# Placement and staged copying of the T1 and T3 split inputs in the paired up-projection, with reordered input splits in the first pair window

A Trainium2 kernel in raw Bass, reviewed for correctness before it was run.

## The reference

~~~python
import jax, jax.numpy as jnp
from jax import lax
import numpy as np
D_MODEL = 1024
BATCH = 1
SEQ = 512
DEPTH = 2
DEC_BATCH = 8
DEC_SEQ = 4
PAST_LEN = 4096
PAGE_SIZE = 128
MIX_WIDTH = D_MODEL
H_GLA = 4
DV_GLA = (MIX_WIDTH // 2) // H_GLA
DK_GLA = DV_GLA // 2
GATE_RANK = 16
GATE_TEMP = 16.0
H_RET = 4
DK_RET = (MIX_WIDTH // 2) // H_RET
DV_RET = DK_RET
D_FF = ((8 * D_MODEL // 3 + 127) // 128) * 128
CHUNK = 64
ROPE_BASE = 10000.0
EPS = 1e-6
PROJ_SIZES = (H_GLA * DK_GLA, H_GLA * DK_GLA, H_GLA * DV_GLA, H_GLA * DV_GLA, GATE_RANK,
              H_RET * DK_RET, H_RET * DK_RET, H_RET * DV_RET, H_RET * DV_RET)
PROJ_COLS = sum(PROJ_SIZES)
kernel_name = "hymba_gla_retnet_macaron_step"
def rmsnorm(x, g):
    xf = x.astype(jnp.float32)
    y = xf * lax.rsqrt(jnp.mean(xf * xf, axis=-1, keepdims=True) + EPS)
    return (y * g.astype(jnp.float32)).astype(x.dtype)
def swiglu(x, w_gu, w_down):
    gate, up = jnp.split(x @ w_gu, 2, axis=-1)
    return (jax.nn.silu(gate) * up) @ w_down
def head_rmsnorm(o, g, dtype):
    B, T, H, dv = o.shape
    y = o * lax.rsqrt(jnp.mean(o * o, axis=-1, keepdims=True) + EPS)
    return (y.reshape(B, T, H * dv) * g.astype(jnp.float32)).astype(dtype)
def rotary(x, pos):
    half = x.shape[-1] // 2
    inv_freq = ROPE_BASE ** (-jnp.arange(half, dtype=jnp.float32) / half)
    ang = pos[:, None] * inv_freq[None, :]
    cos = jnp.cos(ang)[None, :, None, :]
    sin = jnp.sin(ang)[None, :, None, :]
    x1, x2 = x[..., :half], x[..., half:]
    return jnp.concatenate([x1 * cos - x2 * sin, x1 * sin + x2 * cos], axis=-1)
def to_chunks(x):
    B, T, H, d = x.shape
    n = -(-T // CHUNK)
    x = jnp.pad(x, ((0, 0), (0, n * CHUNK - T), (0, 0), (0, 0)))
    return x.reshape(B, n, CHUNK, H, d).transpose(1, 0, 3, 2, 4)
def from_chunks(o, T):
    n, B, H, C, d = o.shape
    return o.transpose(1, 0, 3, 2, 4).reshape(B, n * C, H, d)[:, :T]
def causal_mask():
    return jnp.tril(jnp.ones((CHUNK, CHUNK), dtype=bool))
def gla_chunk(S, inp):
    q, k, v, lg = inp
    b = jnp.cumsum(lg, axis=2)
    o_inter = jnp.einsum('bhtk,bhkv->bhtv', q * jnp.exp(b), S)
    diff = b[:, :, :, None, :] - b[:, :, None, :, :]
    decay = jnp.exp(jnp.where(causal_mask()[:, :, None], diff, -jnp.inf))
    A = jnp.einsum('bhtk,bhsk,bhtsk->bhts', q, k, decay)
    o = o_inter + jnp.einsum('bhts,bhsv->bhtv', A, v)
    b_last = b[:, :, -1:, :]
    S_new = jnp.exp(b_last[:, :, 0, :])[..., None] * S + jnp.einsum('bhsk,bhsv->bhkv', k * jnp.exp(b_last - b), v)
    return S_new, o
def ret_chunk(S, inp):
    q, k, v, lg = inp
    b = jnp.cumsum(lg[..., 0], axis=2)
    o_inter = jnp.exp(b)[..., None] * jnp.einsum('bhtk,bhkv->bhtv', q, S)
    D = jnp.exp(jnp.where(causal_mask(), b[:, :, :, None] - b[:, :, None, :], -jnp.inf))
    A = jnp.einsum('bhtk,bhsk->bhts', q, k) * D
    o = o_inter + jnp.einsum('bhts,bhsv->bhtv', A, v)
    b_last = b[:, :, -1:]
    S_new = jnp.exp(b_last[:, :, 0])[..., None, None] * S + jnp.einsum('bhsk,bhsv->bhkv', k * jnp.exp(b_last - b)[..., None], v)
    return S_new, o
def chunked_scan(step, S0, q, k, v, lg):
    T = q.shape[1]
    xs = tuple(to_chunks(a.astype(jnp.float32)) for a in (q, k, v, lg))
    S, o = lax.scan(step, S0.astype(jnp.float32), xs)
    return from_chunks(o, T), S
def mixer(h, pos, w_in, w_a2, b_a, gn_gla, gn_ret, w_out, s_gla, s_ret):
    B, T, _ = h.shape
    proj = h @ w_in
    offs, acc = [], 0
    for s in PROJ_SIZES[:-1]:
        acc += s
        offs.append(acc)
    q_a, k_a, v_a, g_a, a_lo, q_r, k_r, v_r, g_r = jnp.split(proj, offs, axis=-1)
    qa = q_a.reshape(B, T, H_GLA, DK_GLA) * (DK_GLA ** -0.5)
    ka = k_a.reshape(B, T, H_GLA, DK_GLA)
    va = v_a.reshape(B, T, H_GLA, DV_GLA)
    lg_a = jax.nn.log_sigmoid((a_lo @ w_a2 + b_a).astype(jnp.float32)).reshape(B, T, H_GLA, DK_GLA) / GATE_TEMP
    o_a, S_a = chunked_scan(gla_chunk, s_gla, qa, ka, va, lg_a)
    o_a = head_rmsnorm(o_a, gn_gla, h.dtype) * jax.nn.silu(g_a)
    qr = rotary(q_r.reshape(B, T, H_RET, DK_RET).astype(jnp.float32), pos)
    kr = rotary(k_r.reshape(B, T, H_RET, DK_RET).astype(jnp.float32), pos) * (DK_RET ** -0.5)
    vr = v_r.reshape(B, T, H_RET, DV_RET)
    log_gamma = jnp.log1p(-jnp.exp2(-5.0 - jnp.arange(H_RET, dtype=jnp.float32)))
    lg_r = jnp.broadcast_to(log_gamma[None, None, :, None], (B, T, H_RET, 1))
    o_r, S_r = chunked_scan(ret_chunk, s_ret, qr, kr, vr, lg_r)
    o_r = head_rmsnorm(o_r, gn_ret, h.dtype) * jax.nn.silu(g_r)
    out = jnp.concatenate([o_a, o_r], axis=-1) @ w_out
    return out, S_a.astype(s_gla.dtype), S_r.astype(s_ret.dtype)
def trunk(x, pos, s_gla, s_ret, norm_g, w1_gu, w1_down, w2_gu, w2_down,
          w_in, w_a2, b_a, gn_gla, gn_ret, w_out):
    new_gla, new_ret = [], []
    for l in range(DEPTH):
        n = norm_g[l]
        x = x + 0.5 * rmsnorm(swiglu(rmsnorm(x, n[0]), w1_gu[l], w1_down[l]), n[1])
        m, S_a, S_r = mixer(rmsnorm(x, n[2]), pos, w_in[l], w_a2[l], b_a[l], gn_gla[l], gn_ret[l], w_out[l],
                            s_gla[l], s_ret[l])
        x = x + rmsnorm(m, n[3])
        x = x + 0.5 * rmsnorm(swiglu(rmsnorm(x, n[4]), w2_gu[l], w2_down[l]), n[5])
        new_gla.append(S_a)
        new_ret.append(S_r)
    return x, jnp.stack(new_gla), jnp.stack(new_ret)
def setup_inputs(seed: int = 0) -> dict:
    key = jax.random.key(seed)
    ks = jax.random.split(key, 16)
    f = jnp.float32
    nrm = lambda k, shape, s: jax.random.normal(k, shape, f) * s
    return {
        "x_prompt": nrm(ks[0], (BATCH, SEQ, D_MODEL), 1.0),
        "x_sample": nrm(ks[1], (DEC_BATCH, DEC_SEQ, D_MODEL), 1.0),
        "state_gla": nrm(ks[2], (DEPTH, DEC_BATCH, H_GLA, DK_GLA, DV_GLA), 2.0),
        "state_ret": nrm(ks[3], (DEPTH, DEC_BATCH, H_RET, DK_RET, DV_RET), 2.0),
        "norm_g": 1.0 + nrm(ks[4], (DEPTH, 6, D_MODEL), 0.05),
        "w1_gu": nrm(ks[5], (DEPTH, D_MODEL, 2 * D_FF), D_MODEL ** -0.5),
        "w1_down": nrm(ks[6], (DEPTH, D_FF, D_MODEL), D_FF ** -0.5),
        "w2_gu": nrm(ks[7], (DEPTH, D_MODEL, 2 * D_FF), D_MODEL ** -0.5),
        "w2_down": nrm(ks[8], (DEPTH, D_FF, D_MODEL), D_FF ** -0.5),
        "w_in": nrm(ks[9], (DEPTH, D_MODEL, PROJ_COLS), D_MODEL ** -0.5),
        "w_a2": nrm(ks[10], (DEPTH, GATE_RANK, H_GLA * DK_GLA), GATE_RANK ** -0.5),
        "b_a": nrm(ks[11], (DEPTH, H_GLA * DK_GLA), 0.1),
        "gn_gla": 1.0 + nrm(ks[12], (DEPTH, H_GLA * DV_GLA), 0.05),
        "gn_ret": 1.0 + nrm(ks[13], (DEPTH, H_RET * DV_RET), 0.05),
        "w_out": nrm(ks[14], (DEPTH, MIX_WIDTH, D_MODEL), MIX_WIDTH ** -0.5),
    }
def reference(x_prompt, x_sample, state_gla, state_ret, norm_g, w1_gu, w1_down, w2_gu, w2_down,
              w_in, w_a2, b_a, gn_gla, gn_ret, w_out):
    params = (norm_g, w1_gu, w1_down, w2_gu, w2_down, w_in, w_a2, b_a, gn_gla, gn_ret, w_out)
    B, T, _ = x_prompt.shape
    zero_gla = jnp.zeros((DEPTH, B, H_GLA, DK_GLA, DV_GLA), x_prompt.dtype)
    zero_ret = jnp.zeros((DEPTH, B, H_RET, DK_RET, DV_RET), x_prompt.dtype)
    pos_p = jnp.arange(T, dtype=jnp.float32)
    y_prompt, gla_p, ret_p = trunk(x_prompt, pos_p, zero_gla, zero_ret, *params)
    Ts = x_sample.shape[1]
    pos_s = PAST_LEN + jnp.arange(Ts, dtype=jnp.float32)
    y_sample, gla_s, ret_s = trunk(x_sample, pos_s, state_gla, state_ret, *params)
    return (y_prompt, y_sample, gla_p, ret_p, gla_s, ret_s)
_drawn_inputs = setup_inputs
def setup_inputs(seed=0):
    import zlib
    import numpy as np
    out = dict(_drawn_inputs(seed))
    spreads = {}
    factors = {}
    for name, (base, spread) in spreads.items():
        noise = np.random.default_rng([zlib.crc32(name.encode()), seed]).standard_normal(out[name].shape)
        drawn = base * np.exp(spread * noise) if base else spread * noise
        out[name] = __import__('jax').numpy.asarray(drawn.astype(out[name].dtype))
    for name, factor in factors.items():
        out[name] = (out[name] * factor).astype(out[name].dtype)
    return out
~~~

## The kernel before

This version passed the check below.

Parts that the change does not touch are left out, as marked.

~~~python
from contextlib import ExitStack
import concourse.bass as bass
from concourse import mybir
F32 = mybir.dt.float32
F32R = mybir.dt.float32r
U8 = mybir.dt.uint8
ALU = mybir.AluOpType
ACT = mybir.ActivationFunctionType
AX = mybir.AxisListType
P = 128
EPS = 1e-6
LN_EXP = "natural_log_exp_and_others"
GATE_TEMP = 16.0
SPLIT_SLOTS = 4
UNITS = 4
UNIT_KT = 8
CH = 128
LEVELS = (64, 32, 16, 8, 4, 2, 1)
PLAIN_GROUPS = 3
TERM_INPUTS = (4, 5, 6, 0, 1, 2, 3)
C_ORDER = ("c11", "u2", "u3", "u4_c22", "c12", "c21")
class Signal:
    def __init__(self, sem, per_layer):
        self.sem, self.per = sem, per_layer
    def at(self, l, i):
        return l * self.per + (i + 1)
def const_layout(HR, T, TS, NS):
# ... lines 28 to 34 left out
def trunk_kernel(nc, x_prompt, x_sample, state_gla, state_ret, norm_g, w1_gu, w1_down, w2_gu, w2_down,
                 w_in, w_a2, b_a, gn_gla, gn_ret, w_out, consts, masks,
                 y_prompt, y_sample, gla_p, ret_p, gla_s, ret_s, gammas):
    DEPTH, NS, HG, DKG, DV = state_gla.shape
    HR, DKR = state_ret.shape[2:4]
    TP, D = x_prompt.shape[1:]
    DS = x_sample.shape[1]
    TS = NS * DS
    T = TP + TS
    HALF = T // 2
    TA = 2 * CH
    TOK = (slice(0, TA), slice(TA, T))
    KD = D // P
    KP = KD // 2
    FF = w1_down.shape[1]
    KF = FF // P
    GR = w_a2.shape[1]
    NCH = TP // CH
    HA = HG + HR
    QT = HG * DKG // P
    NN = norm_g.shape[1]
    DOWN_KT = [(KF + UNITS - 1 - u) // UNITS for u in range(UNITS)]
    FULL_KT = [KD] * UNITS
    HELD_UNITS = (0, 1, 2)
    HELD = sum(DOWN_KT[u] for u in HELD_UNITS)
    cc, _ = const_layout(HR, T, TS, NS)
    V_GLA = DEPTH * NN * KD
    V_RET = V_GLA + DEPTH * HG
    V_BA = V_RET + DEPTH * HR
    NV = V_BA + DEPTH * QT
    GLA_V = 2 * HG * DKG
    GLA_G = GLA_V + HG * DV
    A_LO = GLA_G + HG * DV
    RET_Q = A_LO + GR
    RET_K = RET_Q + HR * DKR
    RET_V = RET_K + HR * DKR
    RET_G = RET_V + HR * DV
    IN_GROUPS = (("qk_a", 0), ("q_r", RET_Q), ("k_r", RET_K), ("v_a", GLA_V), ("v_r", RET_V),
                 ("g_a", GLA_G), ("g_r", RET_G))
    NIN = 1 + UNITS * len(IN_GROUPS)
    DOWN_GROUPS, OUT_GROUPS = KD, KD // UNITS
    UP = (0, PLAIN_GROUPS + DOWN_GROUPS + len(IN_GROUPS) + OUT_GROUPS)
    DOWN = (UP[0] + PLAIN_GROUPS, UP[1] + PLAIN_GROUPS)
    WIN = DOWN[0] + DOWN_GROUPS
    WOUT = WIN + len(IN_GROUPS)
    GROUPS = DOWN[1] + DOWN_GROUPS
    NL = len(LEVELS)
    TILE0 = 2 * PLAIN_GROUPS
    NPAIR = KF - TILE0
    TH = T // 2
    KH = KD // 2
    NTERM = len(TERM_INPUTS)
    FIRST_HIGH = 4
    LATE = (NTERM - FIRST_HIGH) * KH
    AWAY0, AWAY1 = KF - LATE, KF - 1
    NAWAY = AWAY1 - AWAY0
    assert NPAIR % 2 == 0 and LATE == 12
    SCAN_SLOT = 5
    STEPS = ["q", "k"] + list(range(NL))
    STEP_SLOTS = [6, 8, 10, 12, 14, 15, 16, 17, 18, 19]
    DIFF_SLOT = dict(zip(STEP_SLOTS, STEPS))
    PROD_SLOT = dict(zip(STEP_SLOTS[1:], STEPS))
    SCORE_SLOT = {t + 1: s for t, s in PROD_SLOT.items() if s not in ("q", "k")}
    SCORE_SLOT.update({21: NL, 22: NL + 1})
    TAKE_SLOT = {t + 1: n for t, n in SCORE_SLOT.items()}
    DIAG_SLOT = STEP_SLOTS[-1] + 1
    ROT0 = 1 + UNITS
    V_LAST = 5 * UNITS
    G0 = V_LAST + 1
    S = NCH
    QUADS = P // TS
    KR, KG = HR * P, QT * P
    IN_ORDER = (1, 2, 3, 0) + tuple(range(4, NIN))
    IN_BANK = [6, 0, 2, 4] + [2 * (t % 2) for t in range(4, NIN)]
    IN_SLOT_STEPS = {23: ("turn", 0), 24: ("scores", 0), 25: ("out", 0), 26: ("turn", 1)}
    HALF_STEPS = {"out": ("squares", "root"), "scores": ("scores", "state")}
    TURN_BANKS = ((4, 5, 6, 7), (5, 6, 7, 3))
    WARM_UP, AHEAD_OF_6 = 7, 4
    STATS_AT, SUMS_AT = (2, 2, 4), 3
    assert NCH == 4
    BANK0 = (4, 4, 0, 4, 0)
    BACK_BANKS = ((2, 3), (5, 7), (1, 3), (5, 7))
    BACK_S_AT, SAMPLE_BANK = 6, 2
    DELTAS_BEHIND = {1: (0, 1), 2: (2, 3), 3: (4,), 4: (5, 6), 5: (7,)}
    UPDATE_ORDER = tuple(range(HG, HA)) + tuple(range(HG))
    with ExitStack() as ctx:
        def sb(name, shape, dt=F32):
            return ctx.enter_context(nc.sbuf_tensor(name, shape, dt))
        def sem(name):
            return ctx.enter_context(nc.semaphore(name))
        def sig(name, per_layer):
            return Signal(sem(name), per_layer)
        def overlay(*tensors):
            out = []
            with ExitStack() as place:
                for name, shape, dt in tensors:
                    out.append(place.enter_context(nc.sbuf_tensor(name, shape, dt)))
# ... lines 132 to 137 left out
        cst = sb("cst", [P, TAB0])
        late_hi, late_lo = overlay(("late_hi", [P, 2, KH, P], F32R), ("late_lo", [P, 3, KH, P], F32R))
        tab = sb("tab", [P, consts.shape[1] - TAB0])
        msk = sb("msk", [P, masks.shape[1]], U8)
        rstd_pre = sb("rstd_pre", [P, T])
        acc = sb("acc", [P, T])
        low_away, = overlay(("low_away", [P, T], F32R))
        sq = sb("sq", [P, 2, T])
        tmp = sb("tmp", [P, 2, T])
        vecs = sb("vecs", [P, NV])
        chunk_decay = sb("chunk_decay", [P, QT, NCH + NS])
        last_hi, = overlay(("last_hi", [P, KH, P], F32R))
        s_gla = sb("s_gla", [P, 2, 2, QT, DV])
        a_raw = sb("a_raw", [P, KD, GR])
        a_w = sb("a_w", [P, KD, 2 * GR], F32R)
        xs_hi, xs_lo = overlay(("xs_hi", [P, KD, T], F32R), ("xs_lo", [P, KD, T], F32R))
        y, = overlay(("y", [P, KD, T], F32))
        _, held = overlay(("ahead_of_held", [P, KD * T], F32), ("held", [P, HELD, 2, P], F32R))
        ret_state, gla_state, v_gla_s, v_split, k_split = overlay(
            ("ret_state", [P, HR, NS, DV], F32), ("gla_state", [P, QT, NS, DV], F32),
            ("v_gla_s", [TS, HG, P], F32), ("v_split", [P, HA, P], F32R),
            ("k_split", [P, HR * P + QT * P], F32R))
        _, v_spread, k_spread = overlay(
            ("ahead_of_spread", [P, (HR + QT) * NS * DV + HG * P], F32), ("v_spread", [P, HA, P], F32),
            ("k_spread", [P, HR + QT, P], F32))
        xb, = overlay(("xb", [P, NTERM, 2, KH, TH], F32R))
        sb("xs_place", [P, 2 * KD * T])
        h_lo, h_hi = overlay(("h_lo", [P, KF, T], F32R), ("h_hi", [P, KF, T], F32R))
        _, t_2 = overlay(("ahead_of_t_2", [P, (LATE + TILE0) * T], F32), ("t_2", [P, KH, TH], F32))
        _, xn = overlay(("ahead_of_xn", [P, (KF + 9) * T], F32), ("xn", [P, 4, KH, TH], F32))
        _, first_t1 = overlay(("ahead_of_first_t1", [P, (KF + 17) * T], F32), ("first_t1", [P, 2, KH, TH], F32R))
        _, first_t3_hi = overlay(("ahead_of_first_t3", [P, (KF - 2) * T], F32), ("first_t3_hi", [P, KH, TH], F32R))
        _, first_t3_lo = overlay(("ahead_of_first_t3_lo", [P, (KF + 7) * T], F32), ("first_t3_lo", [P, KH, TH], F32R))
        x_tok, vec_rows, mask_rows = overlay(("x_tok", [P, NCH + 1, D], F32), ("vec_rows", [P, P], F32),
                                             ("mask_rows", [P, masks.shape[1]], F32))
        y_tok, = overlay(("y_tok", [P, NCH + 1, D], F32))
        (qk_a, b_cum, e_buf, k_lvl, _, q_dec, k_dec, v_t, g_t, q_r, k_r, a_gla, a_gla_s, a_ret_s,
         w_a2_sb) = overlay(
            ("qk_a", [P, 2 * QT, T], F32), ("b_cum", [P, QT, T], F32), ("e_buf", [P, QT, T], F32),
            ("k_lvl", [P, QT, T], F32), ("spare", [P, QT, HALF], F32),
            ("q_dec", [P, QT, T], F32),
            ("k_dec", [P, QT, T], F32),
            ("v_t", [P, HA, T], F32),
            ("g_t", [P, HA, T], F32),
            ("q_r", [P, HR, T], F32), ("k_r", [P, HR, T], F32),
            ("a_gla", [P, 2, NCH, 2, CH], F32),
            ("a_gla_s", [TS, 2, 2, TS], F32), ("a_ret_s", [TS, HR, TS], F32),
            ("w_a2_sb", [2 * GR, QT * P], F32))
        v_tok, k_tok, a_ret, s_ret, o_tok, rms, v_ret_s = overlay(
            ("v_tok", [P, 2, HA, P], F32),
            ("k_tok", [P, HR * P + QT * P], F32),
            ("a_ret", [P, HR, CH], F32),
            ("s_ret", [P, 2, HR, DV], F32),
            ("o_tok", [P, HA, P], F32), ("rms", [P, 2, HA], F32), ("v_ret_s", [TS, HR, P], F32))
        v_rows, = overlay(("v_rows", [P, 2, HA, P], F32R))
        _, y_out, o_lo, o_hi = overlay(("ahead_of_v_t", [P, 7 * QT * T + QT * HALF], F32), ("y_out", [P, KD, T], F32),
                                       ("o_lo", [P, HA, T], F32R), ("o_hi", [P, HA, T], F32R))
        assert KD == HA == 2 * HR
        _, x_sq = overlay(("ahead_of_g_t", [P, (7 * QT + HA) * T + QT * HALF], F32), ("x_sq", [P, KD, T], F32))
        _, q_lvl = overlay(("ahead_of_g_t2", [P, (7 * QT + HA) * T + QT * HALF], F32), ("q_lvl", [P, QT, HALF], F32))
        _, w_third = overlay(("ahead_of_a_gla", [P, (7 * QT + 2 * HA + 2 * HR) * T + QT * HALF], F32),
                             ("w_third", [P, UNIT_KT, 2, P], F32R))
        _, w_fourth = overlay(("ahead_of_fourth", [P, 7 * QT * T + QT * HALF - 2 * UNIT_KT * P], F32),
                              ("w_fourth", [P, UNIT_KT, 2, P], F32R))
        sb("h_place", [P, 2 * KF * T])
        QW = NS * TS
        q_gla_s = acc[:, 0:QT * QW].rearrange("p (q t) -> p q t", t=QW)
# ... lines 205 to 207 left out
        ps = ctx.enter_context(nc.psum_tensor("ps", [P, 8, 512], F32))
        ps_row = ps.rearrange("p b c -> p (b c)")
        def pair(i):
            at = 2 * i * 512 + 512 - TA
            return ps_row[:, at:at + T]
        def bank_part(bank, a):
            return ps[:, bank, 512 - TA:512] if a == 0 else ps[:, bank + 1, 0:T - TA]
        ROOM = 512 - (T - TA)
        STATS_PLACE = ((slice(0, TA), ps[:, 0, 0:TA]), (slice(TA, TA + ROOM), ps[:, 1, T - TA:512]),
# ... lines 217 to 220 left out
        term_hi = [w_hi[:, j] for j in range(SPLIT_SLOTS)] + [late_hi[:, 0], late_hi[:, 1], last_hi[:, :, :]]
        term_lo = [w_lo[:, j] for j in range(SPLIT_SLOTS)] + [late_lo[:, j] for j in range(NTERM - SPLIT_SLOTS)]
        kept, u_2, u_3 = rstd_pre[:, 0:TH], acc[:, 0:TH], acc[:, TH:T]
        h_away = nc.dram_tensor("h_away", [2 * DEPTH, P, NAWAY, T], F32).ap()
        ident, ones, eps = c("ident"), c("ones"), c("eps")
# ... lines 226 to 248 left out
        Y_AT = (0, KD + 1, 2 * KD + 3)
        y_sq, y_read = sig("y_sq", 3 * KD + 4), sig("y_read", 3 * KD + 4)
        acc_step = sig("acc_step", 3 * (KD - 2))
        post_sum, post_log, post_ready = sig("post_sum", 3 * 2), sig("post_log", 3 * 2), sig("post_ready", 3 * 2)
        x_ready = sig("x_ready", 3 * 2 * KP)
        y_scaled = sig("y_scaled", 3 * 2 * KP)
        gate_scaled, up_scaled = sig("gate_scaled", 2 * TILE0), sig("up_scaled", 2 * TILE0)
        gate_silu, h_prod = sig("gate_silu", 2 * TILE0), sig("h_prod", 2 * TILE0)
        xn_ready, t_ready = sig("xn_ready", 2 * KD), sig("t_ready", 2 * 4)
        xb_high, xb_ready = sig("xb_high", 2 * NTERM), sig("xb_ready", 2 * NTERM)
        pair_loaded = [sem(f"pair_loaded{u}") for u in range(UNITS)]
        sum_ready, term_high, term_done = sig("sum_ready", 2 * NPAIR * 4), sig("term_high", 2 * NPAIR * NTERM), sig("term_done", 2 * NPAIR * NTERM)
        outer_ready, inner_ready = sig("outer_ready", 2 * (3 * NPAIR - 1)), sig("inner_ready", 2 * (4 * NPAIR + 1))
        t1_moved, t3_moved = sig("t1_moved", 2), sig("t3_moved", 2 * 2)
        kept_ready, c_ready = sig("kept_ready", 2 * NPAIR), sig("c_ready", 2 * NPAIR * len(C_ORDER))
        pair_silu, h_made = sig("pair_silu", 2 * NPAIR), sig("h_made", 2 * NPAIR)
        sent_away, fetched = sem("sent_away"), [sem(f"fetched{i}") for i in range(3)]
        hh_ready, h_ready = sig("hh_ready", 2 * KF), sig("h_ready", 2 * KF)
        in_read = sig("in_read", NIN)
        z_ready, z_abs, z_min = sig("z_ready", 1), sig("z_abs", 1), sig("z_min", 1)
        z_exp, z_ln, log_gate, b_ready = sig("z_exp", 1), sig("z_ln", 1), sig("log_gate", 1), sig("b_ready", 1)
        swapped, rot_parts, rotated = sig("swapped", 2 * HR), sig("rot_parts", 2 * HR), sig("rotated", 2 * HR)
        silu_done = sig("silu_done", HA)
        diff_ready, exp_ready, prod_ready = sig("diff_ready", NL + 1), sig("exp_ready", NL + 2), sig("prod_ready", NL + 2)
        diag_prod = sig("diag_prod", 1)
        scores_ready, scores_taken, a_zeroed = sig("scores_ready", NL + 2), sig("scores_taken", NL + 2), sig("a_zeroed", 1)
        NSTEP = NCH + 1
# ... lines 276 to 294 left out
        CONV = (slice(0, TA), slice(TA, TP), slice(TP, T))
        def head_gain(l, h):
            return vecs[:, bass.ds(l * HG + ((V_GLA if h < HG else V_RET - HG) + h), 1)]
        def wait(eng, signal, l, i):
            eng.wait_ge(signal.sem, signal.at(l, i))
        def split_slot(u, half):
            return 2 * (u % 2) + half
        def half_units(kt):
            return (0, 0, (kt + 1) // 2), (1, (kt + 1) // 2, kt // 2)
        UNIT_ORDER = tuple((u, half) for u in range(UNITS) for half in range(2))
        PAIR_ORDER = ((0, 0), (1, 0), (0, 1), (1, 1)) + UNIT_ORDER[4:]
# ... lines 306 to 311 left out
        HIGH_ORDER = ((4, 6, 0, 1, 5, 2, 3), (0, 1, 2, 3, 4, 5, 6))
        DVE_LOWS = ((0, 4), (0, 6), (0, 5), (0, 2), (0, 3)) + tuple((n, j) for n in range(1, NPAIR) for j in (2, 3, 4, 5))
        POOL_LOWS = ((0, 0), (0, 1), (1, 0), (1, 1)) + tuple(
            (m, j) for n in range(1, NPAIR) for m, j in ((n, 6), (n + 1, 0), (n + 1, 1)) if m < NPAIR)
        SUM_ORDER = ((3, 1, 2, 4), (1, 2, 4, 3), (3, 1, 2, 4))
        SUM_TERM = {1: 3, 2: 2, 3: 4, 4: 5}
        SUM_BANK = ({1: 3, 2: 2, 3: 1, 4: 0}, {1: 7, 2: 2, 3: 3, 4: 4}, {1: 1, 2: 0, 3: 7, 4: 2})
        def sum_place(n, i):
            return ps[:, SUM_BANK[min(n, 2)][i], :].rearrange("p (k m) -> p k m", k=KH)
        def wait_high(eng, l, f, n, j):
            wait(eng, term_high, l, (f * NPAIR + n) * NTERM + HIGH_ORDER[n > 0].index(j))
        def wait_done(eng, l, f, n, j):
            wait(eng, term_done, l, (f * NPAIR + n) * NTERM + j)
        def wait_term(eng, l, f, n, j):
            if (n, j) in POOL_LOWS:
# ... lines 327 to 338 left out
            elif (l, f) != (0, 0):
                wait_done(eng, l, f - 1, NPAIR - 1, j)
        def term_source(n, j):
            gate, up = 2 * (n % 2), 2 * (n % 2) + 1
            for i, term in SUM_TERM.items():
                if term == j:
                    return sum_place(n, i)
            return {0: raw[:, gate, 0:KH, :], 1: raw[:, gate, KH:KD, :], 6: raw[:, up, KH:KD, :]}[j]
        def low_place(t):
            return h_lo[:, (t + LATE) % KF, :]
        def xb_source(c_):
            return t_2[:, :, :] if c_ == 6 else xn[:, {0: 0, 1: 1, 2: 3, 3: 2, 4: 0, 5: 2}[c_], :, :]
        def xb_part(c_, part, n):
            if c_ == 0 and n < 2:
                return first_t1[:, part]
            if c_ == 1 and n < 2:
                return (first_t3_hi, first_t3_lo)[part][:, :, :]
            return xb[:, c_, part]
        def wait_away(eng, l, f, t):
            eng.wait_ge(sent_away, 16 * ((2 * l + f) * NAWAY + t - AWAY0 + 1))
        def wait_in_tile(eng, l, t):
            wait_unit(eng, l * GROUPS + (WIN + (t - 1) // UNITS), (t - 1) % UNITS)
        def y_buf(q):
            return y_out if q == 1 else y
        held_ends = [sum(DOWN_KT[:u + 1]) * 2 * P for u in HELD_UNITS]
        needs = [min(n for n, end in enumerate(held_ends) if end >= min((k + 1) * T, held_ends[-1])) for k in range(KD)]
        HELD_PLACE = {k: n for k, n in enumerate(needs) if k == 0 or n != needs[k - 1]}
        STATS_BEHIND = {(l, q): (l, q - 1) if q else (l - 1, 2) for l in range(DEPTH) for q in range(3) if l or q}
# ... lines 367 to 371 left out
        THIRD_OWN, LAST_OWN = {2: w_third}, {2: w_third, 3: w_fourth}
        def weight_place(u, half, k0, n, keep, own=None):
            if own is not None:
                return own[:, k0:k0 + n, 0, :], own[:, k0:k0 + n, 1, :]
            if keep:
                at = sum(DOWN_KT[:u]) + k0
                return held[:, at:at + n, 0, :], held[:, at:at + n, 1, :]
            s = split_slot(u, half)
            return w_hi[:, s, 0:n, :], w_lo[:, s, 0:n, :]
        def ahead_of_wait(eng):
            eng.wait_ge(loaded, LOADS)
        YD = KD // 2
        W = YD * P
        X0 = KD + 1
        STATE_DMAS = (3 + QT + HR) * 16
        STATE_LOADS = (QT + HR) * 16
        LOADS = 5 * 16
        @block.sync
        def _(sp):
# ... lines 391 to 420 left out
            def send_away(l, f, t):
                wait(sp, h_ready, l, f * KF + t)
                sp.dma_start(h_away[2 * l + f, :, t - AWAY0, :], low_away[:, :].bitcast(F32)).then_inc(sent_away, 16)
            def fetch(l, f, part):
# ... lines 425 to 481 left out
        def _(pool):
# ... lines 483 to 519 left out
            for l in range(DEPTH):
                for f in range(2):
# ... lines 522 to 524 left out
                    for n, j in POOL_LOWS:
                        if j == 6 and n + 1 < NPAIR:
                            wait_sum(pool, l, f, n + 1, 1)
                        elif j == 6:
                            wait(pool, h_ready, l, f * KF + TILE0 + n - 1)
                        elif (n, j) == (1, 0):
                            wait(pool, h_ready, l, f * KF + TILE0 - 1)
                        term_low(l, f, n, j)
                    with pool.Fori(0, DOWN_GROUPS - 1) as i:
# ... lines 534 to 547 left out
        def _(pe):
# ... lines 549 to 552 left out
            def products(wh, wl, hi, lo, kx, bank, start, stop, parts=(0, 1), turn=0):
                for n, (w, v, k) in enumerate(((wh, hi, kx), (wh, lo, (kx + turn) % KF), (wl, hi, kx))):
                    for a in parts:
                        mm = pe.matmul(bank_part(bank, a), w, v[:, k, TOK[a]], start=(start and n == 0),
# ... lines 557 to 583 left out
            def pair_terms(l, f, n):
                i = f * NPAIR + n
                for j, c_ in enumerate(TERM_INPUTS):
                    wait_term(pe, l, f, n, j)
                    if n == 0:
                        wait(pe, xb_ready, l, f * NTERM + j)
                        if j in (0, 4):
                            wait(pe, up_scaled, l, f * TILE0 + TILE0 - 2 + j // 4)
                    elif j == 0:
                        wait(pe, kept_ready, l, i - 1)
                    else:
                        wait_c(pe, l, f, n - 1, ("c11", "u2", "u4_c22", "u3", "c12", "c21")[j - 1])
                    if n == 2 and c_ == 0:
                        pe.wait_ge(t1_moved.sem, t1_moved.at(l, f))
                    if n == 2 and c_ == 1:
                        pe.wait_ge(t3_moved.sem, t3_moved.at(l, 2 * f + 1))
                    for m, t in late_sums(n, j):
                        wait_term(pe, l, f, m, t)
                    for k in range(KH):
                        for m, (w, part) in enumerate(((term_hi, 0), (term_hi, 1), (term_lo, 0))):
                            mm = pe.matmul(ps[:, j, 0:TH], w[j][:, k, :], xb_part(c_, part, n)[:, k, :],
                                           start=(k == 0 and m == 0), stop=(k == KH - 1 and m == 2))
                    mm.then_inc(term_done.sem, 1)
            def turn_inputs(j, a):
                for d in (2 * j, 2 * j + 1):
                    for c_ in range(2 * a, 2 * a + 2):
                        at = (d % 2 * 2 + c_ % 2) * P
                        mm = pe.transpose(ps[:, TURN_BANKS[a][j], at:at + P], x_tok[:, c_, d * P:(d + 1) * P], ident)
                mm.then_inc(x_turned, 1)
            def turn_others():
# ... lines 614 to 649 left out
            def ffn(l, f):
# ... lines 651 to 665 left out
                def wait_h(k):
                    if not AWAY0 <= k < AWAY1:
                        wait(pe, h_ready, l, f * KF + k)
                    elif (k - AWAY0) % KH == 0:
                        pe.wait_ge(fetched[(k - AWAY0) // KH], 16 * (2 * l + f + 1))
                def down_tile(m, par, before_k=None):
                    k0 = 0
# ... lines 673 to 1045 left out
        def _(act):
# ... lines 1047 to 1059 left out
            def split_high(g, u, kts, halves_of=(0, 1), keep=False, own=None):
                for half in halves_of:
# ... lines 1062 to 1066 left out
                    hi, _ = weight_place(u, half, k0, n, keep, own)
                    act.activation(hi, raw[:, u, k0:k0 + n, :], ACT.Copy).then_inc(hi_split, 1)
            def split_in(l, t):
                if t < NIN:
# ... lines 1071 to 1111 left out
            def plain_high(l, f, t):
                wait(act, h_prod, l, f * TILE0 + t)
                act.activation(h_hi[:, t, :], tmp[:, 0, :], ACT.Copy).then_inc(hh_ready.sem, 1)
            def term_split(l, f, n, j):
                if j in (0, 1):
# ... lines 1117 to 1120 left out
                    wait_sum(act, l, f, n, 3 if j == 4 else 4)
                wait_slot(act, l, f, n, j)
                act.activation(term_hi[j], term_source(n, j), ACT.Copy).then_inc(term_high.sem, 1)
            def xb_split(l, f, c_):
                if c_ in (4, 5):
                    wait(act, xn_ready, l, f * KD + (KH - 1 if c_ == 4 else KD - 1))
                else:
                    if c_ != 2:
                        wait(act, t_ready, l, f * 4 + {6: 2, 0: 1, 1: 3, 3: 4}[c_] - 1)
                    if c_ in (2, 3):
                        act.wait_ge(split_used[SPLIT_SLOTS - 1], 2 * plain_end(l, f) + 1)
                act.activation(xb_part(c_, 0, 0), xb_source(c_), ACT.Copy).then_inc(xb_high.sem, 1)
            def move_t1(l, f):
                act.wait_ge(xb_ready.sem, xb_ready.at(l, f * NTERM + 3))
                act.activation(xb[:, 0], first_t1[:, :, :, :], ACT.Copy).then_inc(t1_moved.sem, 1)
            def move_t3(l, f):
                act.wait_ge(xb_ready.sem, xb_ready.at(l, f * NTERM + 4))
                for part in range(2):
                    act.activation(xb[:, 1, part], xb_part(1, part, 0), ACT.Copy).then_inc(t3_moved.sem, 1)
            def keep(l, f, n):
                wait_done(act, l, f, n, 0)
                if n:
                    wait_c(act, l, f, n - 1, "u2")
                else:
                    wait(act, up_scaled, l, f * TILE0 + TILE0 - 1)
                act.activation(kept, ps[:, 0, 0:TH], ACT.Copy).then_inc(kept_ready.sem, 1)
            def silu_pair(l, f, n):
                wait_c(act, l, f, n, "c12")
                act.activation(tmp[:, 0, :], tmp[:, 0, :], ACT.Silu).then_inc(pair_silu.sem, 1)
            def pair_high(l, f, n):
                wait(act, h_made, l, f * NPAIR + n)
                act.activation(h_hi[:, TILE0 + n, :], tmp[:, 1, :], ACT.Copy).then_inc(hh_ready.sem, 1)
            def down_split(l, f, u, half):
                wait_done(act, l, f, NPAIR - 1, split_slot(u, half))
                split_high(l * GROUPS + DOWN[f], u, DOWN_KT, (half,))
            def pair_window(l, f, n):
                more = n + 1 < NPAIR
                if n:
                    term_split(l, f, n, 6)
                    pair_high(l, f, n - 1)
                    keep(l, f, n)
                    if n == 1:
                        move_t1(l, f)
                else:
                    term_split(l, f, 0, 3)
                    keep(l, f, n)
                    plain_tile(l, f, TILE0 - 1)
                    xb_split(l, f, 2)
                    plain_high(l, f, TILE0 - 1)
                    xb_split(l, f, 3)
                if more:
                    for j in range(6):
                        if n == 1 and j == 2:
                            move_t3(l, f)
                        term_split(l, f, n + 1, j)
                else:
                    for u, half in UNIT_ORDER[0:4]:
                        down_split(l, f, u, half)
                silu_pair(l, f, n)
            def up(l, f):
                act.preload_act_table(ACT.Silu)
                g = l * GROUPS + UP[f]
                for t in range(TILE0 - 1):
                    plain_tile(l, f, t)
                    if t == 2:
                        xb_split(l, f, 4)
                    plain_high(l, f, t)
                    if t == 2:
                        xb_split(l, f, 5)
                    if t < TILE0 - 2:
                        for u in ((1,) if t == 0 else (2 * (t % 2), 2 * (t % 2) + 1)):
                            split_high(g + t // 2 + 1, u, FULL_KT)
                    if t == 2:
                        xb_split(l, f, 6)
                        xb_split(l, f, 0)
                    elif t == 3:
                        xb_split(l, f, 1)
                for j in (4, 6, 0, 1, 5, 2):
                    term_split(l, f, 0, j)
# ... lines 1200 to 1232 left out
            def post_norm(l, q, g0, last_unit, after_tile=None):
                if q != 1:
                    act.preload_act_table_set(LN_EXP)
                if q == 0:
                    act.wait_ge(a_loaded, l * 16 + 16)
                    act.activation(a_w[:, :, 0:GR], a_raw[:, :, :], ACT.Copy).then_inc(a_high.sem, 1)
                for m in range(KD - 1 if q != 1 else KD - 2):
                    split_before(l, q, g0, m)
# ... lines 1241 to 1278 left out
            def swap_halves(l, t):
# ... lines 1280 to 1284 left out
                act.activation(tmp[0:hd, 1, :], src[hd:2 * hd, :], ACT.Copy)
                act.activation(tmp[hd:2 * hd, 1, :], src[0:hd, :], ACT.Copy).then_inc(swapped.sem, 1)
            def act_step(l, kind, c_):
                n, b0 = 2 if c_ == S else HA, BANK0[c_]
                if kind == "turn":
# ... lines 1290 to 1294 left out
                    for i in range(2):
                        act.activation(v_tok[:, c_ % 2, 4 * i:4 * i + 4, :],
                                       ps[:, b0 + i, :].rearrange("p (h v) -> p h v", v=DV), ACT.Copy)
                    act.activation(k_tok[:, KR:KR + KG], ps[:, b0 + 3, 0:KG], ACT.Copy).then_inc(v_tok_ready.sem, 1)
                elif kind == "squares":
                    wait(act, o_ready, l, c_)
# ... lines 1301 to 1321 left out
            def take_sample(l, part):
                wait(act, turned, l, S + part)
                bank = ps[:, BANK0[S] + part, :].rearrange("p (h v) -> p h v", v=DV)
                act.activation((v_gla_s, v_ret_s)[part][:, :, :], bank[0:TS], ACT.Copy)
                act.activation(v_split[:, HG * part:HG * part + HG, :], bank, ACT.Copy).then_inc(v_high.sem, 1)
            def take_sample_keys(l):
                act.activation(k_split[:, KR:KR + KG], ps[:, BANK0[S] + 3, 0:KG], ACT.Copy)
                wait(act, k_decayed, l, 0)
                act.activation(k_split[:, 0:KR], tmp[:, 0, 0:KR], ACT.Copy).then_inc(k_high.sem, 1)
            def store_prompt_states(l):
                last = NCH - 1
# ... lines 1333 to 1365 left out
            act.wait_ge(vec_turned, 1)
            act.activation(vecs[:, :], ps[:, 0, 0:NV], ACT.Copy).then_inc(vec_ready, 1)
            act.wait_ge(vec_ready, 1)
            for l in range(DEPTH):
                for n in (1, 5):
                    g = vecs[:, (l * NN + n) * KD:(l * NN + n + 1) * KD]
                    act.activation(g, g, ACT.Copy, scale=0.5).then_inc(vec_ready, 1)
            for c_ in range(NCH // 2, NCH):
                act.wait_ge(x_loaded[c_ - NCH // 2], 16)
# ... lines 1375 to 1444 left out
            act.wait_ge(y_turned, 5)
            act.activation(y_tok[0:TS, NCH, 0:W], ps[0:TS, 0, :], ACT.Copy).then_inc(y_copied, 1)
            act.wait_ge(states_stored, DEPTH * STATE_DMAS)
        @block.vector
        def _(dve):
# ... lines 1450 to 1473 left out
            def plain_low(l, f, t):
                wait(dve, hh_ready, l, f * KF + t)
                dve.tensor_tensor(low_place(t), tmp[:, 0, :], h_hi[:, t, :].bitcast(F32), ALU.subtract)\
                   .then_inc(h_ready.sem, 1)
                wait(dve, h_ready, l, f * KF + t)
            def norm_inputs(l, f, *ks):
                for k in ks:
                    half = slice(2 * (k // KH), 2 * (k // KH) + 2)
                    dve.scalar_tensor_tensor(out=xn[:, half, k % KH, :], in0=x[:, k, :].rearrange("p (h t) -> p h t", h=2),
                                             scalar=gain(l, 4 * f, k),
                                             in1=rstd_pre[:, :].rearrange("p (h t) -> p h t", h=2),
                                             op0=ALU.mult, op1=ALU.mult).then_inc(xn_ready.sem, 1)
            def xb_low(l, f, i):
                c_ = TERM_INPUTS[i]
                wait(dve, xb_high, l, f * NTERM + i)
                dve.tensor_tensor(xb_part(c_, 1, 0), xb_source(c_), xb_part(c_, 0, 0).bitcast(F32), ALU.subtract)\
                   .then_inc(xb_ready.sem, 1)
            def input_sum(l, f, i):
                if i == 1:
                    wait(dve, xn_ready, l, f * KD + KD - 1)
                    wait(dve, xb_ready, l, f * NTERM)
                    o = dve.tensor_tensor(xn[:, 0], xn[:, 1], xn[:, 0], ALU.subtract)
                elif i == 2:
# ... lines 1497 to 1500 left out
                else:
                    wait(dve, t_ready, l, f * 4 + 1)
                    wait(dve, xb_ready, l, f * NTERM + 1)
                    o = dve.tensor_tensor(xn[:, 2], xn[:, 2], t_2[:, :, :], ALU.subtract)
                o.then_inc(t_ready.sem, 1)
# ... lines 1506 to 1537 left out
            def take_c(l, f, n, which):
# ... lines 1539 to 1547 left out
                elif which == "u4_c22":
                    wait_c(dve, l, f, n, "u3")
                    o = dve.tensor_tensor(tmp[:, :, TH:T], ps[:, 3:4, 0:TH].broadcast_to([P, 2, TH]),
                                          acc[:, :].rearrange("p (u t) -> p u t", u=2), ALU.add)
                elif which == "c12":
                    wait_c(dve, l, f, n, "u4_c22")
                    o = dve.tensor_tensor(tmp[:, 0, TH:T], ps[:, 5, 0:TH], tmp[:, 0, TH:T], ALU.add)
                else:
                    o = dve.tensor_tensor(tmp[:, 1, 0:TH], ps[:, 6, 0:TH], u_3, ALU.add)
                o.then_inc(c_ready.sem, 1)
            def pair_product(l, f, n):
# ... lines 1559 to 1561 left out
            def pair_low(l, f, n):
                t = TILE0 + n
                wait(dve, hh_ready, l, f * KF + t)
                wait(dve, h_made, l, f * NPAIR + n)
                if t < AWAY0 or t == AWAY1:
# ... lines 1567 to 1574 left out
            def pair_window(l, f, n):
# ... lines 1576 to 1588 left out
                        term_sum(l, f, n + 1, 4)
                        term_low(l, f, n + 1, 2)
                        term_low(l, f, n + 1, 3)
                    take_c(l, f, n, "u3")
                    take_c(l, f, n, "u4_c22")
                    if more:
                        term_low(l, f, n + 1, 4)
                    take_c(l, f, n, "c12")
                    if more:
                        term_low(l, f, n + 1, 5)
                else:
                    plain_scale(l, f, TILE0 - 1)
                    term_low(l, f, 0, 3)
                    xb_low(l, f, 5)
                    plain_product(l, f, TILE0 - 1)
                    term_sum(l, f, 1, 1)
                    xb_low(l, f, 6)
                    plain_low(l, f, TILE0 - 1)
                    take_c(l, f, n, "c11")
                    take_c(l, f, n, "u2")
                    term_sum(l, f, 1, 2)
                    take_c(l, f, n, "u3")
                    term_sum(l, f, 1, 4)
                    take_c(l, f, n, "u4_c22")
                    term_sum(l, f, 1, 3)
                    take_c(l, f, n, "c12")
                    for j in (2, 3, 4, 5):
                        term_low(l, f, 1, j)
            def up(l, f):
# ... lines 1618 to 1629 left out
                plain_product(l, f, 2)
                xb_low(l, f, 0)
                plain_low(l, f, 2)
                xb_low(l, f, 1)
                input_sum(l, f, 1)
                input_sum(l, f, 2)
                plain_scale(l, f, 3)
                xb_low(l, f, 2)
                plain_product(l, f, 3)
                input_sum(l, f, 3)
                plain_low(l, f, 3)
                xb_low(l, f, 3)
                input_sum(l, f, 4)
                plain_scale(l, f, 4)
                xb_low(l, f, 4)
                plain_product(l, f, 4)
                plain_low(l, f, 4)
# ... lines 1647 to 2061 left out
_INS = ["x_prompt", "x_sample", "state_gla", "state_ret", "norm_g", "w1_gu", "w1_down", "w2_gu", "w2_down",
        "w_in", "w_a2", "b_a", "gn_gla", "gn_ret", "w_out"]
PAST_LEN = 4096
ROPE_BASE = 10000.0
def _tables(np, HR, DKR, TP, NS, DS):
    TS = NS * DS
    T = TP + TS
# ... lines 2069 to 2077 left out
    pos = np.concatenate([np.arange(TP), np.tile(PAST_LEN + np.arange(DS), NS)]).astype(np.float32)
# ... lines 2079 to 2104 left out
def kernel(**inputs):
# ... lines 2106 to 2112 left out
    DEPTH, NS, HG, DKG, DV = given["state_gla"].shape
    HR, DKR = given["state_ret"].shape[2:4]
    B, TP, D = given["x_prompt"].shape
    DS = given["x_sample"].shape[1]
    given["consts"], given["masks"], gammas = _tables(_np, HR, DKR, TP, NS, DS)
    for name, a in given.items():
        arrays[f"in_{name}_dram"] = a
        args.append(nc.dram_tensor(f"in_{name}_dram", a.shape, _mybir.dt.from_np(a.dtype), kind="ExternalInput").ap())
    outs = [(B, TP, D), (NS, DS, D), (DEPTH, B, HG, DKG, DV), (DEPTH, B, HR, DKR, DV),
            (DEPTH, NS, HG, DKG, DV), (DEPTH, NS, HR, DKR, DV)]
    for i, shape in enumerate(outs):
        args.append(nc.dram_tensor(f"out_{i}_dram", shape, F32, kind="ExternalOutput").ap())
# ... lines 2125 to 2128 left out
~~~

## The change

The up-projection's pair scheme keeps the high and low parts of two derived inputs, T1 and T3, in temporary places until the plain tiles have finished with the `xs` area, then copies them into `xb`. The change spreads that copying over four pair windows (T3 high and low in windows 2 and 3, T1 high and low in windows 4 and 5), one ScalarE copy per window, so that window 1 no longer carries it all. To let T3's low part live longer, `first_t3_lo` moves two tiles up, onto the part of `xn` that T1 no longer needs. The last two input splits in the first window are also issued earlier.

~~~diff
--- before.py
+++ after.py
@@ -166,9 +166,9 @@
         _, t_2 = overlay(("ahead_of_t_2", [P, (LATE + TILE0) * T], F32), ("t_2", [P, KH, TH], F32))
         _, xn = overlay(("ahead_of_xn", [P, (KF + 9) * T], F32), ("xn", [P, 4, KH, TH], F32))
         _, first_t1 = overlay(("ahead_of_first_t1", [P, (KF + 17) * T], F32), ("first_t1", [P, 2, KH, TH], F32R))
         _, first_t3_hi = overlay(("ahead_of_first_t3", [P, (KF - 2) * T], F32), ("first_t3_hi", [P, KH, TH], F32R))
-        _, first_t3_lo = overlay(("ahead_of_first_t3_lo", [P, (KF + 7) * T], F32), ("first_t3_lo", [P, KH, TH], F32R))
+        _, first_t3_lo = overlay(("ahead_of_first_t3_lo", [P, (KF + 9) * T], F32), ("first_t3_lo", [P, KH, TH], F32R))
         x_tok, vec_rows, mask_rows = overlay(("x_tok", [P, NCH + 1, D], F32), ("vec_rows", [P, P], F32),
                                              ("mask_rows", [P, masks.shape[1]], F32))
         y_tok, = overlay(("y_tok", [P, NCH + 1, D], F32))
         (qk_a, b_cum, e_buf, k_lvl, _, q_dec, k_dec, v_t, g_t, q_r, k_r, a_gla, a_gla_s, a_ret_s,
@@ -258,9 +258,9 @@
         xb_high, xb_ready = sig("xb_high", 2 * NTERM), sig("xb_ready", 2 * NTERM)
         pair_loaded = [sem(f"pair_loaded{u}") for u in range(UNITS)]
         sum_ready, term_high, term_done = sig("sum_ready", 2 * NPAIR * 4), sig("term_high", 2 * NPAIR * NTERM), sig("term_done", 2 * NPAIR * NTERM)
         outer_ready, inner_ready = sig("outer_ready", 2 * (3 * NPAIR - 1)), sig("inner_ready", 2 * (4 * NPAIR + 1))
-        t1_moved, t3_moved = sig("t1_moved", 2), sig("t3_moved", 2 * 2)
+        t1_moved, t3_moved = sig("t1_moved", 2 * 2), sig("t3_moved", 2 * 2)
         kept_ready, c_ready = sig("kept_ready", 2 * NPAIR), sig("c_ready", 2 * NPAIR * len(C_ORDER))
         pair_silu, h_made = sig("pair_silu", 2 * NPAIR), sig("h_made", 2 * NPAIR)
         sent_away, fetched = sem("sent_away"), [sem(f"fetched{i}") for i in range(3)]
         hh_ready, h_ready = sig("hh_ready", 2 * KF), sig("h_ready", 2 * KF)
@@ -347,12 +347,13 @@
         def low_place(t):
             return h_lo[:, (t + LATE) % KF, :]
         def xb_source(c_):
             return t_2[:, :, :] if c_ == 6 else xn[:, {0: 0, 1: 1, 2: 3, 3: 2, 4: 0, 5: 2}[c_], :, :]
+        T3_MOVE, T1_MOVE = 2, 4
         def xb_part(c_, part, n):
-            if c_ == 0 and n < 2:
+            if c_ == 0 and n < T1_MOVE + 1 + part:
                 return first_t1[:, part]
-            if c_ == 1 and n < 2:
+            if c_ == 1 and n < T3_MOVE + 1 + part:
                 return (first_t3_hi, first_t3_lo)[part][:, :, :]
             return xb[:, c_, part]
         def wait_away(eng, l, f, t):
             eng.wait_ge(sent_away, 16 * ((2 * l + f) * NAWAY + t - AWAY0 + 1))
@@ -592,12 +593,12 @@
                     elif j == 0:
                         wait(pe, kept_ready, l, i - 1)
                     else:
                         wait_c(pe, l, f, n - 1, ("c11", "u2", "u4_c22", "u3", "c12", "c21")[j - 1])
-                    if n == 2 and c_ == 0:
-                        pe.wait_ge(t1_moved.sem, t1_moved.at(l, f))
-                    if n == 2 and c_ == 1:
-                        pe.wait_ge(t3_moved.sem, t3_moved.at(l, 2 * f + 1))
+                    if c_ == 0 and n - 1 in (T1_MOVE, T1_MOVE + 1):
+                        pe.wait_ge(t1_moved.sem, t1_moved.at(l, 2 * f + n - 1 - T1_MOVE))
+                    if c_ == 1 and n - 1 in (T3_MOVE, T3_MOVE + 1):
+                        pe.wait_ge(t3_moved.sem, t3_moved.at(l, 2 * f + n - 1 - T3_MOVE))
                     for m, t in late_sums(n, j):
                         wait_term(pe, l, f, m, t)
                     for k in range(KH):
                         for m, (w, part) in enumerate(((term_hi, 0), (term_hi, 1), (term_lo, 0))):
@@ -1129,15 +1130,15 @@
                         wait(act, t_ready, l, f * 4 + {6: 2, 0: 1, 1: 3, 3: 4}[c_] - 1)
                     if c_ in (2, 3):
                         act.wait_ge(split_used[SPLIT_SLOTS - 1], 2 * plain_end(l, f) + 1)
                 act.activation(xb_part(c_, 0, 0), xb_source(c_), ACT.Copy).then_inc(xb_high.sem, 1)
-            def move_t1(l, f):
-                act.wait_ge(xb_ready.sem, xb_ready.at(l, f * NTERM + 3))
-                act.activation(xb[:, 0], first_t1[:, :, :, :], ACT.Copy).then_inc(t1_moved.sem, 1)
-            def move_t3(l, f):
-                act.wait_ge(xb_ready.sem, xb_ready.at(l, f * NTERM + 4))
-                for part in range(2):
-                    act.activation(xb[:, 1, part], xb_part(1, part, 0), ACT.Copy).then_inc(t3_moved.sem, 1)
+            def move_part(l, f, n):
+                if n in (T3_MOVE, T3_MOVE + 1):
+                    act.wait_ge(xb_ready.sem, xb_ready.at(l, f * NTERM + 4))
+                    act.activation(xb[:, 1, n - T3_MOVE], xb_part(1, n - T3_MOVE, 0), ACT.Copy).then_inc(t3_moved.sem, 1)
+                elif n in (T1_MOVE, T1_MOVE + 1):
+                    act.wait_ge(xb_ready.sem, xb_ready.at(l, f * NTERM + 3))
+                    act.activation(xb[:, 0, n - T1_MOVE], xb_part(0, n - T1_MOVE, 0), ACT.Copy).then_inc(t1_moved.sem, 1)
             def keep(l, f, n):
                 wait_done(act, l, f, n, 0)
                 if n:
                     wait_c(act, l, f, n - 1, "u2")
@@ -1158,21 +1159,18 @@
                 if n:
                     term_split(l, f, n, 6)
                     pair_high(l, f, n - 1)
                     keep(l, f, n)
-                    if n == 1:
-                        move_t1(l, f)
-                else:
+                    move_part(l, f, n)
+                else:
+                    xb_split(l, f, 2)
                     term_split(l, f, 0, 3)
                     keep(l, f, n)
                     plain_tile(l, f, TILE0 - 1)
-                    xb_split(l, f, 2)
+                    xb_split(l, f, 3)
                     plain_high(l, f, TILE0 - 1)
-                    xb_split(l, f, 3)
                 if more:
                     for j in range(6):
-                        if n == 1 and j == 2:
-                            move_t3(l, f)
                         term_split(l, f, n + 1, j)
                 else:
                     for u, half in UNIT_ORDER[0:4]:
                         down_split(l, f, u, half)
@@ -1597,13 +1595,13 @@
                     if more:
                         term_low(l, f, n + 1, 5)
                 else:
                     plain_scale(l, f, TILE0 - 1)
+                    xb_low(l, f, 5)
                     term_low(l, f, 0, 3)
-                    xb_low(l, f, 5)
                     plain_product(l, f, TILE0 - 1)
+                    xb_low(l, f, 6)
                     term_sum(l, f, 1, 1)
-                    xb_low(l, f, 6)
                     plain_low(l, f, TILE0 - 1)
                     take_c(l, f, n, "c11")
                     take_c(l, f, n, "u2")
                     term_sum(l, f, 1, 2)
~~~

## The check

The check is the build for the chip, then a run in the instruction-level simulator with its race detector on. The run must end, and the outputs must be finite and agree with the reference within bounds. The ways it can end:

A. it passes
B. a data race: two accesses to the same memory (SBUF, PSUM or DRAM) that nothing orders, a PSUM bank conflict among them
C. a semaphore race: a wait that different increments can meet, or an increment or clear that is not ordered with a wait and can change what the wait sees
D. deadlock or hang: instructions wait on each other for ever, whether the build finds the cycle, the simulator stops, or the run times out
E. NaN or inf turns up in an output or on the way
F. wrong values: finite, but they differ from the reference by more than the check allows
G. a read of memory that was never written or still holds another tile's data, or an access out of bounds
H. the build refuses the kernel: no space, an operand or instruction that the hardware rules do not allow, or a check of the builder such as low-precision accumulation
I. the chip stops the program with an error

## The review, before the run

Sizes: T=544, TH=272, KH=4, KF=22, TILE0=6, NPAIR=16. One `[KH, TH]` block is 2T. Places below are counted in T from the start of `h_place`; `h_hi` tile t is place 22+t.

**Move counts.** `move_part` increments `t3_moved` at n=2 and 3 and `t1_moved` at n=4 and 5. That is four per layer each, matching `sig(..., 2 * 2)`. PE waits at n=3, 4 (T3) and n=5, 6 (T1) with index `2 * f + n - 1 - MOVE`. `xb_part` switches part 0 at MOVE+1 and part 1 at MOVE+2, the same trips. Safe.

**Destination of the moves.** `xb[:, 0:2]` is `xs_hi`. `keep` waits on `term_done` before every move, so PE has left the plain tiles. Safe.

**first_t3_hi**, places 20–21, is the low part of tiles 8 and 9. PE reads it for n≤2 and ACT copies it in window 2. `pair_low(2)` writes tile 8 after `hh_ready` from ACT's window 3 and after `h_made(2)`. Safe.

**first_t1**, places 39–42, is `h_hi` 17–20, written by pairs 11–14. The last read is at n=5. Safe.

**first_t3_lo against later writers.** Places 31–32 are `h_hi` 9 and 10. `pair_high(3)` writes tile 9 in window 4, behind `h_made(3)`. That follows PE's n=3 reads. It also follows ACT's window 3 copy, through `silu_pair(3)` and `pair_product`. Safe.

**Window 0 order.** `xb_high` and `xb_ready` still count 2 then 3. `xb_split(2)` now runs before `keep(0)` and overwrites `xs_lo` rows 0–1. PE's last readers of those rows are the half-0 units. `term_split(0, 2)` must already have waited for slot 2, whose last plain use is unit (3,0). The remaining unit (3,1) reads rows 4–7. `xb_low(5)` follows `plain_scale(5)`, and `xb_split(3)` follows `keep(0)`. No cycle appears: PE's term 0 needs neither input, and `plain_product(5)` needs only the silu from ACT.

**first_t3_lo against earlier users: the least trusted place.** Places 31–32 are exactly `xn[:, 0]`, which holds T1 after `input_sum(1)`. The users of T1 are:
- ACT's `xb_split(0)`, ordered by `xb_high`.
- DVE's `input_sum(2)`, ordered by `input_sum(4)`'s wait on `t_ready` index 1.
- DVE's `xb_low(3)`, which reads `xb_source(0)`, that is `xn[:, 0]`.

`xb_low(4)` then writes `first_t3_lo` over the bytes `xb_low(3)` read. DVE's order is `xb_low(3)`, `input_sum(4)`, `plain_scale(4)`, `xb_low(4)`. The visible waits in between are `t_ready` index 1, `xb_ready` index 1 and `xb_high` index 4. None implies that `xb_low(3)` has completed. ACT's `xb_split(1)` waits only for `t_ready` index 2, which DVE signals before `xb_low(3)`. No wait for `xb_ready` at `f * NTERM + 3` stands there. The order rests on DVE's program order alone.

Elsewhere the kernel does not rely on that. `input_sum(1)` waits on `xb_ready` index 0 before overwriting `xn[:, 0]`. `input_sum(4)` waits on index 1 before overwriting `xn[:, 2]`. `plain_low` ends with a wait on its own `h_ready`, whose only apparent use is to protect DVE's read of `tmp[:, 0]` from DVE's next write. These waits suggest that the detector counts same-engine write-after-read as unordered without a semaphore. Before the change, `first_t3_lo` lay on `h_hi` 7–8, clear of `xn`.

The values would come out right on an in-order engine, so a failure here would be a race report. If the detector accepts program order for write-after-read, nothing else found should stop the kernel. The hidden body of `plain_scale` might also hold a covering wait, though none is likely.

Shapes, F32R dtypes and initialised reads look unchanged.

Chances: A 41%, B 49%, C 1%, D 3%, E 1%, F 3%, G 1%, H 1%, I 0%.

Forecast: B.

## The result

The version failed with a data race.

~~~text
RaceCondition: Single-core race (core 0)
WRITE(first_t3_lo) without proper synchronization with prior op READ(xn) which is DVE instruction #67, but this WRITE is only synchronized with DVE instructions through #66.
Prior Instruction I-24275 : DVE TensorTensor wait:S[xb_high]>=4 out=[dt.float32r@first_t1_set+1088:[[2176, 128], [1, 1088]]] in=[dt.float32@xn_set:[[4352, 128], [1, 1088]], dt.float32@first_t1_set:[[2176, 128], [1, 1088]]] op=AluOpType.subtract  update:S[xb_ready]++1
Current Instruction I-24284 : DVE TensorTensor wait:S[xb_high]>=5 out=[dt.float32r@first_t3_lo_set:[[1088, 128], [1, 1088]]] in=[dt.float32@xn_set+1088:[[4352, 128], [1, 1088]], dt.float32@first_t3_hi_set:[[1088, 128], [1, 1088]]] op=AluOpType.subtract  update:S[xb_ready]++1
~~~

## The repair

A later version passed the same check. Against the failing version:

~~~diff
--- before.py
+++ after.py
@@ -1478,18 +1478,20 @@
                 for k in ks:
                     half = slice(2 * (k // KH), 2 * (k // KH) + 2)
                     dve.scalar_tensor_tensor(out=xn[:, half, k % KH, :], in0=x[:, k, :].rearrange("p (h t) -> p h t", h=2),
                                              scalar=gain(l, 4 * f, k),
                                              in1=rstd_pre[:, :].rearrange("p (h t) -> p h t", h=2),
                                              op0=ALU.mult, op1=ALU.mult).then_inc(xn_ready.sem, 1)
             def xb_low(l, f, i):
                 c_ = TERM_INPUTS[i]
                 wait(dve, xb_high, l, f * NTERM + i)
+                if c_ == 1:
+                    wait(dve, xb_ready, l, f * NTERM + 3)
                 dve.tensor_tensor(xb_part(c_, 1, 0), xb_source(c_), xb_part(c_, 0, 0).bitcast(F32), ALU.subtract)\
                    .then_inc(xb_ready.sem, 1)
             def input_sum(l, f, i):
                 if i == 1:
                     wait(dve, xn_ready, l, f * KD + KD - 1)
                     wait(dve, xb_ready, l, f * NTERM)
                     o = dve.tensor_tensor(xn[:, 0], xn[:, 1], xn[:, 0], ALU.subtract)
                 elif i == 2:
                     wait(dve, t_ready, l, f * 4)
~~~

## Why

The fault is an unordered reuse of memory, created by one moved offset. `("ahead_of_first_t3_lo", [P, (KF + 9) * T], F32)` puts `first_t3_lo` at the same offset as `xn`, whose own line reads `("ahead_of_xn", [P, (KF + 9) * T], F32)`. A `[P, KH, TH]` block is 4·272 = 1088 elements, or 2T. So `first_t3_lo` now covers exactly `xn[:, 0]`. Before the change it began at `(KF + 7) * T` and ended where `xn` begins.

The tool's two instructions can be identified from their operands and waits.

- **The prior read.** It waits for `S[xb_high]>=4`. Since `at(0, i)` is `i + 1`, this is `xb_low(0, 0, 3)`, where `TERM_INPUTS[3]` is 0. It reads `xn_set` at offset 0, which is `xb_source(0)` = `xn[:, 0]`, and writes `first_t1_set+1088`, which is `first_t1[:, 1]`.
- **The current write.** It waits for `S[xb_high]>=5`, so it is `xb_low(0, 0, 4)` with `c_` equal to 1. It reads `xn_set+1088`, which is `xn[:, 1]`, and writes `first_t3_lo`, the bytes the prior instruction read.

In DVE's `up` the order is `plain_low(l, f, 3)`, `xb_low(l, f, 3)`, `input_sum(l, f, 4)`, `plain_scale(l, f, 4)`, `xb_low(l, f, 4)`. No wait printed between `xb_low(3)` and `xb_low(4)`'s write implies that `xb_low(3)` has completed:

- `input_sum(4)` waits for `t_ready` index 1 and `xb_ready` index 1, both signalled by earlier work.
- The wait for `xb_high` index 4 reaches back through ACT's `xb_split(l, f, 1)`, which waits for `t_ready` index 2. DVE signals that in `input_sum(3)`, before `xb_low(3)`.

The last order covering DVE's own work is the wait that ends `plain_low(3)`, which stands directly before `xb_low(3)`. That fits the message: the write is ordered through #66 and the unordered read is #67. The body of `plain_scale` is not printed, but the report shows that it supplied no covering wait. The detector does not take DVE's program order as ordering this read before the later write.

The repair adds one wait to `xb_low`: for `c_ == 1`, `wait(dve, xb_ready, l, f * NTERM + 3)`. `c_ == 1` occurs only at `i` = 4, and index 3 is the increment `xb_low(3)` itself attaches. In the printed code `xb_low` is the only place that increments `xb_ready`, in order of `i`. The value can therefore be met only once `xb_low(3)` has completed. It cannot block for ever, because the producer stands earlier in the same DVE stream. The index includes `l` and `f`, so all four passes are covered.

This cures the missing order rather than hiding it: the semaphore fires on completion of the reading instruction, and the write stands behind it. The overlap stays, now as a legal reuse.

The repair's diff contains nothing else. The staged `move_part`, the larger `t1_moved` count, PE's new waits and the reordered splits in the first pair window are therefore unchanged in a version that passed, and they were not the cause. Restoring `(KF + 7) * T` would remove this overlap, but it would also put `first_t3_lo` back on `h_hi` tiles 7 and 8 while its reads now last longer; that is not run.

The evidence does not settle whether the failing version's numbers would have been right, since the race report is all that is shown of the run.

## On a chip

Nothing shown measures a VectorE write after an earlier VectorE read, so harm on a chip is not established. At least `input_sum(4)` runs between the two instructions, and the Trainium skill's page "VectorE: DVE Perf Modes" reports that one intervening DVE operation removed the stale reads it measured for read-after-write. Damage here therefore looks unlikely, but that is an inference from a different hazard.

## The review in hindsight

The review forecast B and named the exact pair of accesses later reported. The step that decided it was placing both overlays in units of T: "Places 31–32 are exactly `xn[:, 0]`". It then listed the users of T1, the value those bytes last held, instead of stopping at the later writers in `h_hi`.

For the last reader, `xb_low(3)`, it went through the visible waits in between and traced the one on `xb_high` back through ACT. It found that `xb_split(1)` waits only for `t_ready` index 2, signalled too early. It also looked for the wait on `xb_ready` at `f * NTERM + 3`, which is the line the repair adds.

The doubt about whether the detector accepts program order was weighed by the kernel's own habits: `input_sum(1)` waits for `xb_ready` index 0 before it overwrites `xn[:, 0]`. That existing wait guards the same kind of reuse on the same engine and was strong evidence. Leaving A at 41% gave it somewhat less weight than it carried.

## What to carry to other kernels

When a change moves a buffer inside a shared region, compute the new range and list the last readers of whatever lay there before, those on the writing engine included. For each one, find a wait that can only be met after that reader completes, and trace indirect waits through other engines to the increment they really stand on. In this check, DVE's program order did not order a DVE read before a later DVE write; a wait on the reader's own completion semaphore did.
